# A change to a kernel

A Trainium2 kernel in raw Bass. Each change is traced through the code before it is run; then its result is given, and at the end why.

## The inputs

From the reference program:

~~~python
D_MODEL = 1024
BATCH = 1
SEQ = 512
DEPTH = 1
CHUNK = 64
EPS = 1e-6
D_RNN = 1024
RNN_BLOCKS = 8
RNN_BW = D_RNN // RNN_BLOCKS
CONV_W = 4
RG_C = 8.0
GLA_HEADS = 4
GLA_DK = 128
GLA_DV = 256
GLA_RANK = 16
GLA_TAU = 16.0
N_EXPERTS = 128
TOP_K = 8
D_EXPERT = 256
D_SHARED = 256
ROUTED_SCALE = 2.5
MOE_BLOCK = 64
IN_SPLITS = (D_RNN, D_RNN, GLA_HEADS * GLA_DK, GLA_HEADS * GLA_DK, GLA_HEADS * GLA_DV, GLA_HEADS * GLA_DV, GLA_RANK, D_MODEL, D_MODEL)
N_IN = 2 * D_RNN + 2 * GLA_HEADS * GLA_DK + 2 * GLA_HEADS * GLA_DV + GLA_RANK + 2 * D_MODEL
kernel_name = 'hybrid_rglru_gla_moe_adaln_encoder'
_drawn_inputs = setup_inputs
def setup_inputs(seed: int = 0) -> dict:
    key = jax.random.key(seed)
    ks = jax.random.split(key, 32)
    L, D = DEPTH, D_MODEL
    def nrm(k, shape, scale):
        return jax.random.normal(k, shape, jnp.float32) * scale
    def gain(k, shape):
        return 1.0 + 0.02 * jax.random.normal(k, shape, jnp.float32)
    a_pow = jax.random.uniform(ks[12], (L, D_RNN), jnp.float32, minval=0.9, maxval=0.999)
    a0 = a_pow ** (1.0 / RG_C)
    rg_lambda = jnp.log(a0) - jnp.log1p(-a0)
    return {
        'x': nrm(ks[0], (BATCH, SEQ, D), 1.0),
        'c': nrm(ks[1], (BATCH, D), 1.0),
        'ada_w': nrm(ks[2], (L, D, 6 * D), 0.5 * D ** -0.5),
        'ada_b': nrm(ks[3], (L, 6 * D), 0.02),
        'norm1_g': gain(ks[4], (L, D)),
        'w_in': nrm(ks[5], (L, D, N_IN), D ** -0.5),
        'conv_w': nrm(ks[6], (L, CONV_W, D_RNN), CONV_W ** -0.5),
        'conv_b': nrm(ks[7], (L, D_RNN), 0.02),
        'rg_wa': nrm(ks[8], (L, RNN_BLOCKS, RNN_BW, RNN_BW), RNN_BW ** -0.5),
        'rg_ba': nrm(ks[9], (L, D_RNN), 0.02),
        'rg_wx': nrm(ks[10], (L, RNN_BLOCKS, RNN_BW, RNN_BW), RNN_BW ** -0.5),
        'rg_bx': nrm(ks[11], (L, D_RNN), 0.02),
        'rg_lambda': rg_lambda,
        'gla_w_up': nrm(ks[13], (L, GLA_RANK, GLA_HEADS * GLA_DK), GLA_RANK ** -0.5),
        'gla_b_up': nrm(ks[14], (L, GLA_HEADS * GLA_DK), 0.02),
        'gla_norm_g': gain(ks[15], (L, GLA_HEADS, GLA_DV)),
        'w_branch_a': nrm(ks[16], (L, D_RNN, D), D_RNN ** -0.5),
        'w_branch_b': nrm(ks[17], (L, GLA_HEADS * GLA_DV, D), (GLA_HEADS * GLA_DV) ** -0.5),
        'w_out': nrm(ks[18], (L, D, D), D ** -0.5),
        'norm2_g': gain(ks[19], (L, D)),
        'router_w': nrm(ks[20], (L, D, N_EXPERTS), D ** -0.5),
        'router_b': nrm(ks[21], (L, N_EXPERTS), 0.01),
        'exp_w_gu': nrm(ks[22], (L, N_EXPERTS, D, 2 * D_EXPERT), D ** -0.5),
        'exp_w_down': nrm(ks[23], (L, N_EXPERTS, D_EXPERT, D), D_EXPERT ** -0.5),
        'shared_w_gu': nrm(ks[24], (L, D, 2 * D_SHARED), D ** -0.5),
        'shared_w_down': nrm(ks[25], (L, D_SHARED, D), D_SHARED ** -0.5),
        'final_g': gain(ks[26], (D,)),
    }
def setup_inputs(seed=0):
    import zlib
    import numpy as np
    out = dict(_drawn_inputs(seed))
    spreads = {}
    factors = {'norm1_g': 3.348,
     'rg_ba': 49.061,
     'rg_bx': 37.958,
     'gla_b_up': 7.915,
     'gla_norm_g': 22.325,
     'final_g': 7.63,
     'conv_b': 4.903,
     'norm2_g': 6.638,
     'router_b': 4.176}
    for name, (base, spread) in spreads.items():
        noise = np.random.default_rng([zlib.crc32(name.encode()), seed]).standard_normal(out[name].shape)
        drawn = base * np.exp(spread * noise) if base else spread * noise
        out[name] = __import__('jax').numpy.asarray(drawn.astype(out[name].dtype))
    for name, factor in factors.items():
        out[name] = (out[name] * factor).astype(out[name].dtype)
    return out
~~~

## The kernel

This version passes the check below. Parts that the changes do not touch are left out, as marked.

~~~python
from contextlib import ExitStack
import concourse.bass as bass
from concourse import mybir
ALU = mybir.AluOpType
ACT = mybir.ActivationFunctionType
F32 = mybir.dt.float32
F32R = mybir.dt.float32r
BF16 = mybir.dt.bfloat16
U32 = mybir.dt.uint32
AX_X = mybir.AxisListType.X
P = 128
T = 512
TT = T // P
D = 1024
KT = D // P
NC = 512
CHUNK = 64
NCHUNK = T // CHUNK
HEADS = 4
DK = 128
DV = 256
RANK = 16
RNN_BLOCKS = 8
CONV_W = 4
RG_C = 8.0
EPS = 1e-6
E = 128
# ... lines 28 to 36 stand in the diff
ADA_AFTER = {("ya", 0): (4, 5), ("ga", 1): (6, 7), ("ya", 1): (8, 9), ("out", 0): (10, 11)}
PIECES = 4
PK = KT // PIECES
SPLITS = 5
# ... lines 41 to 79 left out
def layer_program(nc, x, c, ada_w, ada_b, norm1_g, w_in, conv_w, conv_b, rg_wa, rg_ba, rg_wx, rg_bx,
# ... lines 81 to 86 left out
    with ExitStack() as ctx:
        def sb(name, shape, dt=F32, where=ctx):
            return where.enter_context(nc.sbuf_tensor(name, shape, dt))
        def sem(name):
            return ctx.enter_context(nc.semaphore(name))
        psum = ctx.enter_context(nc.psum_tensor("psum", [P, BANKS, NC], F32))
        u2_dram = nc.dram_tensor("u2_rows", (T, D), F32, kind="Internal").ap()
        sum_dram = nc.dram_tensor("expert_sum", (T + P, D), F32, kind="Internal").ap()
        x_tok = sb("x_tok", [P, TT, D])
        ident = sb("ident", [P, P])
# ... lines 97 to 99 left out
        iota_row = sb("iota_row", [P, P])
        block_start = sb("block_start", [P, TABLE])
# ... lines 102 to 104 left out
        stat = sb("stat", [P, 8])
        rstd = sb("rstd", [P, 8])
        mods = sb("mods", [P, 8, NC])
        g2_row = mods[:, 6:8, :].rearrange("p a b -> p (a b)")
        row_a = sb("row_a", [P, D])
        tmp_tok = sb("tmp_tok", [P, 2, D])
# ... lines 111 to 117 stand in the diff
        w_hi = sb("w_hi", [P, SPLITS, PK, NC], F32R, mix)
        w_lo = sb("w_lo", [P, SPLITS, PK, NC], F32R, mix)
        raw_part = ExitStack()
        oT = sb("oT", [P, KT, T], F32, raw_part)
        gate_w = sb("gate_w", [P, 2, RNN_BLOCKS, P], F32, raw_part)
        raw_part.close()
        o_hi = sb("o_hi", [P, KT, T], F32R, mix)
        o_lo = sb("o_lo", [P, KT, T], F32R, mix)
# ... lines 126 to 129 left out
        er = x_tok[:, 0:2].rearrange("p t (a n) -> p (t a) n", a=2)
        qT = x_tok[:, 2:4].rearrange("p t (a n) -> p (t a) n", a=2)
# ... lines 132 to 140 left out
        t1, t2 = tmp_tok[:, 1, 0:T], tmp_tok[:, 1, T:2 * T]
# ... lines 142 to 144 left out
        c_col = sb("c_col", [P, KT], F32, mix)
        decay = sb("decay", [P, HEADS, NCHUNK], F32, mix)
        later = sb("later", [P, P], F32, mix)
        in_chunk = sb("in_chunk", [P, 2], F32, mix)
# ... lines 149 to 177 stand in the diff
        expert_of = mods[0:1, 2, 0:TABLE].bitcast(U32)
        live_of = mods[0:1, 3, 0:TABLE].bitcast(U32)
        pick = scores[:, 0:2].bitcast(BF16).rearrange("p a (b n) -> p (a b) n", b=2)
# ... lines 181 to 199 stand in the diff
        act_emptied = sem("act_emptied")
        dve_emptied = sem("dve_emptied")
        act_own = sem("act_own")
# ... lines 203 to 209 left out
        piece_in = [sem(f"piece_in{p}") for p in range(PIECES)]
# ... lines 211 to 222 left out
        sums1, sums2, sums3 = [sem(f"sums{i}") for i in (1, 2, 3)]
# ... lines 224 to 243 left out
        nb_ready = sem("nb_ready")
        over_ready = sem("over_ready")
        tables_ready = sem("tables_ready")
# ... lines 247 to 267 stand in the diff
        scattered = sem("scattered")
        experts_done = sem("experts_done")
        found = sem("found")
        add_ready = sem("add_ready")
        step_done = sem("step_done")
        sum_started = sem("sum_started")
        h2_res = sem("h2_res")
        sum_in = sem("sum_in")
        out_ready = sem("out_ready")
        stored = sem("stored")
        def bank(name):
            return psum[:, J[name] % BANKS, :]
# ... lines 280 to 307 left out
        S = {name: n for n, name in enumerate(split_names)}
# ... lines 309 to 315 left out
        def split_hi(act, name):
            for p in range(PIECES):
                act.wait_ge(piece_in[p], 16 * (C[name] + 1))
                before = PIECES * S[name] + p - SPLITS
                if before >= 0:
                    m, q = divmod(before, PIECES)
                    if q < PIECES - 1:
                        act.wait_ge(split_used, (PIECES - 1) * m + q + 1)
                    else:
                        wait_job(act, last_job(split_names[m]))
                act.activation(w_hi[:, place_of(name, p)], raw(p), ACT.Copy).then_inc(hi_ready, 1)
        def split_lo(dve, name):
            for p in range(PIECES):
                at = place_of(name, p)
                dve.wait_ge(hi_ready, PIECES * S[name] + p + 1)
                dve.tensor_tensor(w_lo[:, at], raw(p), w_hi[:, at].bitcast(F32), ALU.subtract).then_inc(pieces_done, 1)
        sgu_w = ring[:, 0]
# ... lines 333 to 340 stand in the diff
        moe_bank = lambda n: psum[:, n, :]
        def live_blocks(eng, ask=True):
            with eng.Fori(0, SPANS) as span:
                live_span = eng.value_load(live_of[0:1, bass.ds(span * (SPAN * UNROLL), 1)], min_val=0, max_val=1)
                with eng.If(live_span > 0):
                    with eng.Fori(0, SPAN) as group:
                        i = span * SPAN + group
                        for s in range(UNROLL):
                            b = i * UNROLL + s
                            if not ask:
                                yield i, s, b
                                continue
                            live = eng.value_load(live_of[0:1, bass.ds(b, 1)], min_val=0, max_val=1)
                            with eng.If(live > 0):
                                yield i, s, b
                    eng.nop()
        block = ctx.enter_context(nc.Block())
        @block.sync
        def _(sp):
            for n, (name, src) in enumerate(chunks):
                for p in range(PIECES):
                    if n:
                        sp.wait_ge(pieces_done, PIECES * (n - 1) + p + 1)
                    sp.dma_start(raw(p), src[:, PK * p:PK * p + PK]).then_inc(piece_in[p], 16)
            sp.wait_ge(pieces_done, PIECES * len(chunks))
            sp.dma_start(sgu_w, k_major(shared_w_gu[0])).then_inc(shared_in[0], 16)
            sp.wait_ge(m_split, KT)
            sp.dma_start(sdown_w, shared_w_down[0].rearrange("(j p) n -> p j n", p=P)).then_inc(shared_in[1], 16)
# ... lines 369 to 403 stand in the diff
                sp.wait_ge(out_ready, t + 1)
                sp.dma_start(out[0].rearrange("(t p) d -> p t d", p=P)[:, t], x_tok[:, t]).then_inc(stored, 16)
            sp.wait_ge(stored, 16 * TT)
        @block.gpsimd
        def _(pool):
# ... lines 409 to 412 left out
            own(pool.memset(ident[:], 0.0))
# ... lines 414 to 425 left out
            own(pool.iota(iota_row[:], [[1, P]], base=0, channel_multiplier=0, allow_small_or_imprecise_dtypes=True))
            own(pool.iota(block_start[:], [[P, TABLE]], base=0, channel_multiplier=0, allow_small_or_imprecise_dtypes=True))
            own(pool.iota(dummy_row[:], [[0, 1]], base=T + 1, channel_multiplier=1, allow_small_or_imprecise_dtypes=True))
            own(pool.memset(later[CHUNK:P, 0:CHUNK], 0.0))
            pool.nop().then_inc(consts_ready, 1)
            wait_job(pool, ("out", 1, TT - 1))
            pool.memset(xg[:], 0.0).then_inc(xg_zero, 1)
            own(pool.iota(tok_cols[:, :, 0:1], [[0, TT], [0, 1]], base=1, channel_multiplier=1, allow_small_or_imprecise_dtypes=True))
            own(pool.iota(tok_cols[:, :, 1:2], [[P, TT], [0, 1]], base=0, channel_multiplier=0, allow_small_or_imprecise_dtypes=True))
            pool.nop().then_inc(xg_zero, 1)
            for t in range(2):
# ... lines 437 to 468 stand in the diff
            own = Own(act, act_own)
            act.dma_start(c_col[:], c.rearrange("o (k p) -> p (o k)", p=P), allow_slow_non_contiguous=True).then_inc(c_in, 16)
            act.dma_start(x_first, x_rows).then_inc(x_in, 16)
            act.dma_start(vec_rows[CW:CW + 32, :], conv_w[0].rearrange("j (k p) -> (j k) p", p=P)).then_inc(rows_in, 16)
            for at, v in ((CB, conv_b), (BA, rg_ba), (BX, rg_bx), (LAM, rg_lambda)):
                act.dma_start(vec_rows[at:at + 8, :], v.rearrange("o (k p) -> (o k) p", p=P)).then_inc(rows_in, 16)
            act.dma_start(vec_rows[GN:GN + 8, :], gla_norm_g[0].rearrange("h (k p) -> (h k) p", p=P)).then_inc(rows_in, 16)
            act.dma_start(row_a[:], norm1_g.broadcast_to([P, D])).then_inc(small_in, 16)
            act.dma_start(sh1sc1[:].rearrange("p a n -> p (a n)"), ada_b[:, 0:4 * NC].broadcast_to([P, 4 * NC])).then_inc(small_in, 16)
# ... lines 478 to 483 left out
            act.activation(c_col[:], c_col[:], ACT.Silu).then_inc(c_ready, 1)
            act.wait_ge(x_in, 16)
            for t in range(TT):
                if t:
                    act.wait_ge(sums1, t)
                act.activation(tmp_tok[:, 0], x_first[:, t], ACT.Square, accum_out=stat[:, t:t + 1]).then_inc(sums1, 1)
            act.wait_ge(sums1, TT)
            act.wait_ge(consts_ready, 1)
            act.activation(rstd[:, 0:TT], stat[:, 0:TT], ACT.Sqrt, bias=eps[:], scale=1.0 / D).then_inc(roots1, 1)
            act.wait_ge(small_in, 16 * SMALL)
            act.activation(wlr_hi[:], wlr[:], ACT.Copy).then_inc(lr_split, 1)
            for t in range(TT):
                for g in range(2):
                    wait_job(act, ("uT", t, g))
                    act.activation(uT_hi[:, 4 * g:4 * g + 4, t * P:(t + 1) * P], bank(("uT", t, g)).rearrange("p (k n) -> p k n", k=4), ACT.Copy).then_inc(u_hi, 1)
            split_hi(act, ("v", 0))
            wait_job(act, "lr")
            act.activation(lrT[0:RANK, :], bank("lr")[0:RANK, :], ACT.Copy).then_inc(act_emptied, 1)
# ... lines 502 to 588 left out
            for gate, y in (("gb", "yb"), ("ga", "ya")):
                for j in range(KT):
# ... lines 591 to 600 left out
                    if j == 3:
                        if gate == "ga":
                            act.wait_ge(hg_split, KT)
                            act.dma_start(mods[:].rearrange("p a n -> p (a n)"), ada_b[:, 4 * NC:12 * NC].broadcast_to([P, 8 * NC])).then_inc(mods_in, 16)
                        split_hi(act, (gate, 1))
                if gate == "gb":
                    split_hi(act, ("ga", 0))
                    wait_job(act, ("yb", KT - 1))
                    for j in range(KT):
                        act.wait_ge(gated, j + 1)
                        act.activation(o_hi[:, j], hgT[:, j], ACT.Copy).then_inc(hg_hi, 1)
            wait_job(act, ("ga", KT - 1))
            for j in range(KT):
# ... lines 614 to 616 left out
                act.activation(uT_hi[:, j], mT[:, j], ACT.Copy).then_inc(m_hi, 1)
            split_hi(act, ("out", 1))
            act.dma_start(row_a[:], norm2_g.broadcast_to([P, D])).then_inc(n2_in, 16)
            act.wait_ge(h_res, TT)
            wait_emptied(act, ("ada", 11))
            act.dma_start(router[:], k_major(router_w[0])).then_inc(router_in, 16)
# ... lines 623 to 629 stand in the diff
                act.wait_ge(u2_ready, t + 1)
                act.dma_start(u2_dram.rearrange("(t p) d -> p t d", p=P)[:, t], tmp_tok[:, t % 2]).then_inc(u2_out[t % 2], 16)
                for g in range(2):
                    wait_job(act, ("u2T", t, g))
                    act.activation(u2T[:, 4 * g:4 * g + 4, t * P:(t + 1) * P], bank(("u2T", t, g)).rearrange("p (k n) -> p k n", k=4), ACT.Copy).then_inc(act_emptied, 1)
            for t in range(TT):
                wait_job(act, ("router", t))
                act.activation(scores[:, t], bank(("router", t))[:, 0:E], ACT.Sigmoid).then_inc(act_emptied, 1)
            act.dma_start(row_a[:], final_g.rearrange("(o d) -> o d", o=1).broadcast_to([P, D])).then_inc(fg_in, 16)
            for t in range(TT):
# ... lines 640 to 642 left out
                act.activation(sgate, bank(("sgu", t))[:, 0:DE], ACT.Silu).then_inc(sgate_ready, 1)
            for t in range(TT):
                wait_job(act, ("shT", t))
                act.activation(shT[:, :, t * P:(t + 1) * P], bank(("shT", t))[:, 0:2 * P].rearrange("p (j n) -> p j n", j=2), ACT.Copy).then_inc(act_emptied, 1)
            for n in range(2):
                for t in range(TT):
                    wait_job(act, ("sdown", n, t))
# ... lines 650 to 687 stand in the diff
        def _(dve):
            own = Own(dve, dve_own)
            tt, ts, stt = dve.tensor_tensor, dve.tensor_scalar, dve.scalar_tensor_tensor
# ... lines 691 to 693 left out
            def ada_sum(i, acc):
# ... lines 695 to 697 left out
                for p in range(PIECES):
                    dve.wait_ge(piece_in[p], 16 * (c0 + 1))
                    if p:
                        dve.wait_ge(pieces_done, PIECES * c0 + p)
# ... lines 702 to 705 left out
                    stt(acc, raw(p)[:, 1], c_col[:, PK * p + 1:PK * p + 2], acc, ALU.mult, ALU.add).then_inc(pieces_done, 1)
            def ada_row(i, row):
                wait_job(dve, ("ada", i))
                tt(row, bank(("ada", i)), row, ALU.add).then_inc(dve_emptied, 1)
# ... lines 710 to 720 left out
            def u_lo(t):
                for g in range(2):
                    dve.wait_ge(u_hi, 2 * t + g + 1)
                    at = uT_lo[:, 4 * g:4 * g + 4, t * P:(t + 1) * P]
# ... lines 725 to 963 left out
            ts(sel[:, 0], bank("bstart_row")[:, 0:E], float(P), 1.0, ALU.mult, ALU.add).then_inc(dve_emptied, 1)
            wait_emptied(dve, "bstart_row")
            ts(over[:], block_start[:], n_col[:, 3:4], None, ALU.is_ge).then_inc(over_ready, 1)
# ... lines 967 to 979 left out
            ts(expert_row[:, 0:TABLE], bank("table")[0:1, 0:TABLE], float(E - 1), None, ALU.min).then_inc(dve_emptied, 1)
# ... lines 981 to 983 left out
            own(tt(fresh_row[:, 1:TABLE], expert_row[:, 1:TABLE], expert_row[:, 0:TABLE - 1], ALU.not_equal))
            own.settle()
            own(tt(fresh_row[:, 0:TABLE], fresh_row[:, 0:TABLE], live_row, ALU.mult))
            own.settle()
            own(dve.tensor_copy(fresh_of, fresh_row[:, 0:TABLE]))
            own.settle()
            own(dve.tensor_tensor_scan(live_row, fresh_row[:, 0:TABLE], fresh_row[:, 0:TABLE], -1.0, ALU.add, ALU.bypass))
            own.settle()
            own(dve.tensor_copy(order_of, live_row))
            dve.wait_ge(xg_zero, 2)
            own(dve.tensor_copy(pick_cols[:, :, 0:2], tok_cols[:]))
            own.settle()
            dve.nop().then_inc(tables_ready, 1)
            def pick_rows(n):
# ... lines 998 to 1007 stand in the diff
                dve.wait_ge(found, 4 * n + 1)
                stt(got[:, 5:6], got[:, 0:1], -1.0, got[:, 1:2], ALU.add, ALU.add).then_inc(found, 1)
                dve.wait_ge(found, 4 * n + 2)
                stt(got[:, 6:7], got[:, 5:6], 0.0, dummy_row[:], ALU.is_lt, ALU.mult).then_inc(found, 1)
# ... lines 1012 to 1052 stand in the diff
                own(own2)
                own.settle()
                tt(x_tok[:, t], x_tok[:, t], sum_tok[:, t], ALU.add).then_inc(h2_res, 1)
            dve.wait_ge(fg_in, 16)
            for t in range(TT):
# ... lines 1058 to 1060 left out
                stt(x_tok[:, t], x_tok[:, t], rstd[:, t:t + 1], row_a[:], ALU.mult, ALU.mult).then_inc(out_ready, 1)
        @block.tensor
        def _(pe):
# ... lines 1064 to 1069 left out
            def product(name, lhs, rhs, dst=None, tiles=KT):
                start_job(name)
                dst = bank(name) if dst is None else dst
                for k in range(tiles):
                    mm = pe.matmul(dst, lhs(k), rhs(k), start=(k == 0), stop=(k == tiles - 1))
                end_job(mm)
            def turn(name, src, tiles):
                start_job(name)
                for i, k in enumerate(tiles):
                    mm = pe.transpose(bank(name)[:, i * P:(i + 1) * P], src(k), ident[:])
                end_job(mm)
            def split_jobs(name, names, acts_hi, acts_lo, tokens_out):
                for j, job in enumerate(names):
                    start_job(job)
                    cols = slice(j * P, (j + 1) * P)
                    for k in range(KT):
# ... lines 1086 to 1088 left out
                        at = place_of(name, p)
                        for n, (w, acts) in enumerate(((w_hi, acts_hi), (w_hi, acts_lo), (w_lo, acts_hi))):
                            lhs, rhs = w[:, at, k % PK], acts[:, k]
                            lhs, rhs = (rhs[:, cols], lhs) if tokens_out else (lhs[:, cols], rhs)
                            mm = pe.matmul(bank(job), lhs, rhs, start=(k == 0 and n == 0), stop=(k == KT - 1 and n == 2))
# ... lines 1094 to 1117 left out
            for k in range(KT):
                for n, (w, acts) in enumerate(((wlr_hi, uT_hi), (wlr_hi, uT_lo), (wlr_lo, uT_hi))):
                    mm = pe.matmul(bank("lr")[0:RANK, :], w[:, k], acts[:, k], start=(k == 0 and n == 0), stop=(k == KT - 1 and n == 2))
# ... lines 1121 to 1130 left out
            for h in range(HEADS):
                for t in range(TT):
                    at = h * NCHUNK + 2 * t
                    mm = pe.matmul(bank("tot")[:, at:at + 2], la[:, t, h * DK:(h + 1) * DK], in_chunk[:], start=True, stop=True)
# ... lines 1135 to 1137 left out
            for n in range(NCHUNK + 1):
                if n < NCHUNK:
                    t, lo = n // 2, (n % 2) * CHUNK
                    wait_emptied(pe, ("k", t))
                    for g in range(2):
                        start_job(("kv", n, g))
                        for h in range(2 * g, 2 * g + 2):
                            mm = pe.matmul(bank(("kv", n, g))[:, (h % 2) * DV:(h % 2 + 1) * DV], er[lo:lo + CHUNK, t, h * DK:(h + 1) * DK],
                                           v_tok[lo:lo + CHUNK, t, h * DV:(h + 1) * DV], start=True, stop=True)
                        end_job(mm)
                if n >= 1:
# ... lines 1149 to 1152 left out
                    for j in range(KT):
                        mm = pe.matmul(bank(("o", m))[:, j * CHUNK:(j + 1) * CHUNK], state[:, m % 2, j // 2, (j % 2) * P:(j % 2 + 1) * P],
# ... lines 1155 to 1198 left out
            for t in range(TT):
                for i in range(t + 1):
                    mm = pe.matmul(bank("pos")[:, t * E:(t + 1) * E], tri[:] if i == t else ones_b[:], mask_b[:, i], start=(i == 0), stop=(i == t))
            end_job(mm)
            pe.wait_ge(nb_ready, 1)
            product("bstart_col", lambda k: tri[:], lambda k: nb_rep[:, 0:1], dst=bank("bstart_col")[:, 0:1], tiles=1)
            product("bstart_row", lambda k: nb_rep[:], lambda k: tri[:], dst=bank("bstart_row")[:, 0:E], tiles=1)
            pe.wait_ge(over_ready, 1)
            product("table", lambda k: ones_b[:, 0:1], lambda k: over[:], dst=bank("table")[0:1, 0:TABLE], tiles=1)
# ... lines 1208 to 1210 left out
            pe.wait_ge(shared_in[1], 16)
            wait_emptied(pe, ("shT", TT - 1))
            for n in range(2):
# ... lines 1214 to 1264 stand in the diff
def kernel(**inputs):
    import numpy as _np
    import concourse.bacc as _bacc
    from concourse import mybir as _mybir
# ... lines 1269 to 1275 left out
    result = nc.dram_tensor("result", (1, T, D), _mybir.dt.float32, kind="ExternalOutput").ap()
# ... lines 1277 to 1279 left out
~~~

## The check

Each version is built for the chip and then run in the instruction-level simulator with its race detector on. The run must end, and the outputs must be finite and agree with the reference within bounds. A version can fail by a data race, a semaphore race, a deadlock, NaN or inf, wrong values, a read of memory that it has not written, or a refusal by the build. The simulator fills memory that was never written with NaN and refuses most reads of bytes that still belong to an earlier tile.

## Change 1, to the kernel above

~~~diff
--- before.py
+++ after.py
@@ -28,9 +28,11 @@
 TOP_K = 8
 DE = 256
 MOE_BLOCKS = (T * TOP_K - E) // P + E
-UNROLL, SPAN = 3, 6
+UNROLL, SPAN = 4, 4
 SPANS = -(-MOE_BLOCKS // (UNROLL * SPAN))
-TABLE = SPANS * SPAN * UNROLL + UNROLL
+AHEAD = 3
+TABLE = SPANS * SPAN * UNROLL + 2 * UNROLL
+HALVES = 3
 ROUTED_SCALE = 2.5
 BANKS = 8
 W_RX, W_RG, W_Q, W_K, W_V, W_OG, W_LR, W_GA, W_GB = 0, 1024, 2048, 2560, 3072, 4096, 5120, 5136, 6160
@@ -111,7 +113,11 @@
         ring_place = ExitStack()
         ring = sb("ring", [P, 2, KT, NC], F32, ring_place)
         ring_place.close()
-        gu_hi = sb("gu_hi", [P, 2, KT, 2 * DE], F32R)
+        ew_place = ExitStack()
+        ew_hi = sb("ew_hi", [P, 2, 2 * HALVES, D], F32R, ew_place)
+        ew_place.close()
+        mix_floor = ExitStack()
+        sb("mix_floor", [P, 2 * KT, NC], F32, mix_floor)
         mix = ExitStack()
         uT_hi = sb("uT_hi", [P, KT, T], F32R, mix)
         uT_lo = sb("uT_lo", [P, KT, T], F32R, mix)
@@ -149,29 +155,33 @@
         state = tmp_tok[:, :, :].rearrange("p s (h v) -> p s h v", h=HEADS)
         CW, CB, BA, BX, LAM, GN = 0, 32, 40, 48, 56, 64
         mix.close()
+        mix_floor.close()
         moe = ExitStack()
-        gu_lo = sb("gu_lo", [P, 2, KT, 2 * DE], F32R, moe)
-        gu_raw = sb("gu_raw", [P, KT, 2 * DE], F32, moe)
-        w_dn = sb("w_dn", [P, UNROLL, 2, D], F32, moe)
+        sb("under_ew_hi", [P, 2, 2 * HALVES, D], F32, moe)
+        ew_lo = sb("ew_lo", [P, 2, 2 * HALVES, D], F32R, moe)
+        ew_raw = sb("ew_raw", [P, 2 * HALVES, D], F32, moe)
         rows_place = ExitStack()
         u2T = sb("u2T", [P, KT, T], F32, rows_place)
         rows_place.close()
-        xT_hi = sb("xT_hi", [P, KT, P], F32R, moe)
-        xT_lo = sb("xT_lo", [P, KT, P], F32R, moe)
-        over_rest = sb("over_rest", [P, KT, P * 2], F32, moe)
-        xg = sb("xg", [P, UNROLL, D], F32, moe)
-        xT = sb("xT", [P, KT, P], F32, moe)
-        y_rows = sb("y_rows", [P, D], F32, moe)
-        router = sb("router", [P, KT, E], F32, moe)
+        xT_hi = sb("xT_hi", [P, 2, KT, P], F32R, moe)
+        xT_lo = sb("xT_lo", [P, 2, KT, P], F32R, moe)
+        xg = sb("xg", [P, 2, D], F32, moe)
+        y_rows = tmp_tok
+        w_left = ew_raw[:, 3, 0:TT * E].rearrange("p (t e) -> p t e", t=TT)
+        router = ew_raw[:, 4].rearrange("p (k e) -> p k e", k=KT)
+        square = ew_raw[:, 5]
         bias_row = sb("bias_row", [P, E], F32, moe)
         scores = sb("scores", [P, TT, E], F32, moe)
         sel = sb("sel", [P, TT, E], F32, moe)
         slot = sb("slot", [P, TT, E], F32, moe)
+        hT_place = ExitStack()
+        hT_hi = sb("hT_hi", [P, 2, P], F32R, hT_place)
+        hT_lo = sb("hT_lo", [P, 2, P], F32R, hT_place)
+        hT_place.close()
         mask = sb("mask", [P, TT, E], F32, moe)
         mask_b = sb("mask_b", [P, TT, E], BF16, moe)
         top8 = sb("top8", [P, TT, TOP_K], F32, moe)
         w3 = sb("w3", [P, TT, E, 3], BF16, moe)
-        w_left = sb("w_left", [P, TT, E], F32, moe)
         n_col = sb("n_col", [P, 8], F32, moe)
         nb_rep = sb("nb_rep", [P, P], BF16, moe)
         over = sb("over", [P, TABLE], BF16, moe)
@@ -181,19 +191,19 @@
         pick_cols = sb("pick_cols", [P, TT, 5], BF16, moe)
         tok_cols = sb("tok_cols", [P, TT, 2], F32, moe)
         got = sb("got", [P, 8], F32, moe)
+        rel = sb("rel", [P, TT, 1], F32, moe)
         row_idx = sb("row_idx", [P, UNROLL, 1], U32, moe)
         order_of = mods[0:1, 4, 0:TABLE].bitcast(U32)
         fresh_of = mods[0:1, 5, 0:TABLE].bitcast(U32)
-        add_idx = sb("add_idx", [P, UNROLL, 1], U32, moe)
+        add_idx = sb("add_idx", [P, 2, 1], U32, moe)
         live_count = sb("live_count", [1, 1], U32, moe)
         row_w = sb("row_w", [P, UNROLL], F32, moe)
         gate_h = sel[:, 0:2].rearrange("p a n -> p (a n)")
         h_tok = sel[:, 2:4].rearrange("p a n -> p (a n)")
-        hT = mask[:, 0:2]
-        live_row = xT[0:1, 0:2].rearrange("p a n -> p (a n)")[:, 0:TABLE]
-        expert_row = xT[0:1, 2:4].rearrange("p a n -> p (a n)")
-        fresh_row = xT[0:1, 4:6].rearrange("p a n -> p (a n)")
-        sgate = xT[:, 0:2].rearrange("p a n -> p (a n)")
+        live_row = square[0:1, 0:TABLE]
+        expert_row = square[0:1, 256:512]
+        fresh_row = square[0:1, 512:768]
+        sgate = square[:, 0:DE]
         sum_tok = u2T[:, :, :].rearrange("p (t a) n -> p t (a n)", a=2)
         moe.close()
         job_done = sem("job_done")
@@ -247,21 +257,22 @@
         sgate_ready = sem("sgate_ready")
         sh_ready = sem("sh_ready")
         xg_zero = sem("xg_zero")
-        w_loaded = [sem(f"w_loaded{s}") for s in range(UNROLL)]
+        rel_ready = sem("rel_ready")
         pick_ready = sem("pick_ready")
         idx_psum = sem("idx_psum")
         idx_ready = sem("idx_ready")
-        gathered = [sem(f"gathered{s}") for s in range(UNROLL)]
+        gathered = [sem(f"gathered{s}") for s in range(2)]
         xT_psum = sem("xT_psum")
         xT_ready = sem("xT_ready")
         xT_hi_ready = sem("xT_hi_ready")
-        gu_in = [sem(f"gu_in{p}") for p in range(PIECES)]
-        gu_hi_ready = sem("gu_hi_ready")
-        gu_split = sem("gu_split")
+        ew_in = [sem(f"ew_in{p}") for p in range(HALVES)]
+        ew_hi_ready = sem("ew_hi_ready")
+        ew_split = sem("ew_split")
         gu_done = sem("gu_done")
         silu_done = sem("silu_done")
         h_ready = sem("h_ready")
         hT_psum = sem("hT_psum")
+        hT_hi_ready = sem("hT_hi_ready")
         hT_ready = sem("hT_ready")
         y_psum = sem("y_psum")
         y_ready = sem("y_ready")
@@ -333,8 +344,19 @@
         sdown_w = ring[:, 1, 0:4].rearrange("p (j a) n -> p j (a n)", j=2)
         sh_tok = ring[:, 1, 4:6].rearrange("p a (t n) -> p (a t) n", n=DE)
         shT = ring[:, 1, 6:8]
-        expert_gu = exp_w_gu[0].rearrange("e (p k) f -> e p k f", k=KT)
-        expert_dn = exp_w_down[0].rearrange("e (j p) n -> e p j n", p=P)
+        expert_gu = exp_w_gu[0].rearrange("e (p k) f -> e p (k f)", k=KT)
+        expert_dn = exp_w_down[0].rearrange("e (p j) n -> e p (j n)", j=2)
+        def ew_source(e, p):
+            one = expert_gu[bass.ds(e, 1), :, 2 * D * p:2 * D * p + 2 * D] if p < 2 else expert_dn[bass.ds(e, 1)]
+            return one.rearrange("o p n -> p (o n)")
+        def ew_place_of(w, order, p):
+            return w[:, bass.ds(order % 2, 1), 2 * p:2 * p + 2].rearrange("p o c n -> p (o c n)")
+        def ew_raw_of(p):
+            return ew_raw[:, 2 * p:2 * p + 2].rearrange("p c n -> p (c n)")
+        def gu_of(w, order, k):
+            return w[:, bass.ds(order % 2, 1), k // 2, k % 2 * NC:k % 2 * NC + NC].rearrange("p o n -> p (o n)")
+        def dn_of(w, order, j, g):
+            return w[:, bass.ds(order % 2, 1), 4 + j, g * NC:g * NC + NC].rearrange("p o n -> p (o n)")
         x_rows = x[0].rearrange("(t p) d -> p t d", p=P)
         SMALL = 5
         GU, HT, IDX, Y0 = 2, 3, 4, 5
@@ -369,35 +391,14 @@
             wait_job(sp, ("out", 1, TT - 1))
             wait_emptied(sp, ("out", 1, TT - 1))
             sp.wait_ge(tables_ready, 1)
-            def load_down(b, s, done=None):
-                live = sp.value_load(live_of[0:1, bass.ds(b, 1)], min_val=0, max_val=1)
-                with sp.If(live > 0):
-                    e = sp.value_load(expert_of[0:1, bass.ds(b, 1)], min_val=0, max_val=E - 1)
-                    fresh = sp.value_load(fresh_of[0:1, bass.ds(b, 1)], min_val=0, max_val=1)
-                    order = sp.value_load(order_of[0:1, bass.ds(b, 1)], min_val=0, max_val=E)
-                    place = order % UNROLL
-                    if done is not None:
-                        sp.wait_ge(y_psum, done)
-                    sp.dma_start(w_dn[:, bass.ds(place, 1)].rearrange("p o j n -> p (o j) n"), expert_dn[bass.ds(e, 1)].rearrange("o p j n -> p (o j) n"),
-                                 cond=fresh > 0, bounds_check="skip_entire_dma").then_inc(w_loaded[s], 16)
-            def load_gu(b, first=False):
+            for i, s, b in live_blocks(sp, ask=False):
                 fresh = sp.value_load(fresh_of[0:1, bass.ds(b, 1)], min_val=0, max_val=1)
                 with sp.If(fresh > 0):
                     e = sp.value_load(expert_of[0:1, bass.ds(b, 1)], min_val=0, max_val=E - 1)
                     order = sp.value_load(order_of[0:1, bass.ds(b, 1)], min_val=0, max_val=E)
-                    for p in range(PIECES):
-                        if not first:
-                            sp.wait_ge(gu_split, order * PIECES + p + 1)
-                        sp.dma_start(gu_raw[:, PK * p:PK * p + PK], expert_gu[bass.ds(e, 1), :, PK * p:PK * p + PK].rearrange("o p k f -> p (o k) f")).then_inc(gu_in[p], 16)
-            load_gu(0, first=True)
-            load_down(0, 0)
-            load_gu(1)
-            load_down(1, 1)
-            load_gu(2)
-            load_down(2, 2)
-            for i, s, b in live_blocks(sp, ask=False):
-                load_gu(b + UNROLL)
-                load_down(b + UNROLL, s, 2 * b + 4)
+                    for p in range(HALVES):
+                        sp.wait_ge(ew_split, order * HALVES + p + 1)
+                        sp.dma_start(ew_raw_of(p), ew_source(e, p)).then_inc(ew_in[p], 16)
             sp.wait_ge(experts_done, 1)
             sp.dma_start(sum_tok, sum_dram[0:T].rearrange("(t p) d -> p t d", p=P)).then_inc(sum_in, 16)
             for t in range(TT):
@@ -437,32 +438,36 @@
                 pool.wait_ge(u2_out[t % 2], 32)
             pool.wait_ge(sum_started, 16)
             pool.wait_ge(xg_zero, 1)
-            pool.dma_start(sum_dram[T:T + P], xg[:, 0]).then_inc(scattered, 16)
-            pool.wait_ge(scattered, 16)
+            for s in range(2):
+                pool.dma_start(sum_dram[T:T + P], xg[:, 0]).then_inc(scattered, 16)
+                pool.wait_ge(scattered, 16 * s + 16)
             pool.wait_ge(tables_ready, 1)
             def step(n):
                 if not isinstance(n, int) or n > 0:
                     pool.wait_ge(step_done, n)
                 pool.tensor_tensor(step_word[:], ones[0:1, 0:1], ones[0:1, 0:1], ALU.mult).then_inc(step_done, 1)
-            def gather(b, s, n):
-                pool.wait_ge(idx_ready, b + 1)
-                step(n)
-                pool.indirect_dma_start(xg[:, s], None, u2_dram, bass.IndirectOffsetOnAxis(row_idx[:, s], 0),
-                                        bounds_check=T - 1, oob_is_err=False).then_inc(gathered[s], 16)
+            def gather(n, s, at):
+                pool.wait_ge(idx_ready, n + 1)
+                step(at)
+                pool.indirect_dma_start(xg[:, s % 2], None, u2_dram, bass.IndirectOffsetOnAxis(row_idx[:, s], 0),
+                                        bounds_check=T - 1, oob_is_err=False).then_inc(gathered[s % 2], 16)
             gather(0, 0, 0)
             gather(1, 1, 1)
+            pool.wait_ge(xT_psum, 1)
+            gather(2, 2, 2)
             for i, s, b in live_blocks(pool):
-                pool.wait_ge(xT_psum, 2 * b + 2)
-                gather(b + 2, (s + 2) % UNROLL, 2 * b + 2)
-                pool.wait_ge(scattered, 16 * b + 16)
-                pool.wait_ge(y_ready, 2 * b + 4)
+                pool.wait_ge(xT_psum, b + 2)
+                gather(b + AHEAD, (s + AHEAD) % UNROLL, 2 * b + 3)
+                pool.wait_ge(scattered, 16 * b + 32)
+                pool.wait_ge(y_ready, b + 2)
                 pool.wait_ge(add_ready, b + 1)
-                step(2 * b + 3)
-                pool.indirect_dma_start(sum_dram, bass.IndirectOffsetOnAxis(add_idx[:, s], 0), y_rows[:], None,
+                step(2 * b + 4)
+                pool.indirect_dma_start(sum_dram, bass.IndirectOffsetOnAxis(add_idx[:, s % 2], 0), y_rows[:, s % 2], None,
                                         compute_op=ALU.add, bounds_check=T + P - 1, oob_is_err=True).then_inc(scattered, 16)
             live_n = pool.value_load(live_count[0:1, 0:1], min_val=1, max_val=MOE_BLOCKS)
-            pool.wait_ge(scattered, 16 * live_n + 16)
-            pool.wait_ge(step_done, 2 * live_n + 2)
+            pool.wait_ge(scattered, 16 * live_n + 32)
+            pool.wait_ge(step_done, 2 * live_n + 3)
+            pool.wait_ge(xT_ready, live_n + 2)
             pool.tensor_tensor(step_word[:], ones[0:1, 0:1], ones[0:1, 0:1], ALU.mult).then_inc(experts_done, 1)
         @block.scalar
         def _(act):
@@ -623,7 +628,7 @@
             act.dma_start(bias_row[:], router_b.broadcast_to([P, E])).then_inc(router_in, 16)
             for t in range(TT):
                 act.wait_ge(h_res, TT + t + 1)
-                act.activation(xT[:].rearrange("p k n -> p (k n)"), x_tok[:, t], ACT.Square, accum_out=stat[:, 4 + t:5 + t]).then_inc(sums2, 1)
+                act.activation(square, x_tok[:, t], ACT.Square, accum_out=stat[:, 4 + t:5 + t]).then_inc(sums2, 1)
                 act.wait_ge(sums2, t + 1)
                 act.activation(rstd[:, 4 + t:5 + t], stat[:, 4 + t:5 + t], ACT.Sqrt, bias=eps[:], scale=1.0 / D).then_inc(roots2, 1)
             for t in range(TT):
@@ -650,38 +655,46 @@
                     act.activation(sum_tok[:, t, n * NC:(n + 1) * NC], bank(("sdown", n, t)), ACT.Copy).then_inc(act_emptied, 1)
             wait_emptied(act, ("sdown", 1, TT - 1))
             act.dma_start(sum_dram[0:T].rearrange("(t p) d -> p t d", p=P), sum_tok).then_inc(sum_started, 16)
-            def turned_rows(n):
-                for g in range(2):
-                    act.wait_ge(xT_psum, 2 * n + 1 + g)
-                    act.activation(xT_hi[:, 4 * g:4 * g + 4], moe_bank(g).rearrange("p (k n) -> p k n", k=4), ACT.Copy).then_inc(xT_hi_ready, 1)
-            def expert_hi(n):
+            def rows_hi(n, s):
+                act.wait_ge(xT_psum, n + 1)
+                act.activation(xT_hi[:, s % 2].rearrange("p k n -> p (k n)"), psum[:, 0:2, :].rearrange("p g n -> p (g n)"), ACT.Copy).then_inc(xT_hi_ready, 1)
+            def expert_hi(n, pieces):
                 fresh = act.value_load(fresh_of[0:1, bass.ds(n, 1)], min_val=0, max_val=1)
                 with act.If(fresh > 0):
                     order = act.value_load(order_of[0:1, bass.ds(n, 1)], min_val=0, max_val=E)
-                    for p in range(PIECES):
-                        act.wait_ge(gu_in[p], order * 16 + 16)
-                        act.activation(gu_hi[:, bass.ds(order % 2, 1), PK * p:PK * p + PK].rearrange("p o k f -> p (o k) f"),
-                                       gu_raw[:, PK * p:PK * p + PK], ACT.Copy).then_inc(gu_hi_ready, 1)
+                    for p in pieces:
+                        act.wait_ge(ew_in[p], order * 16 + 16)
+                        act.activation(ew_place_of(ew_hi, order, p), ew_raw_of(p), ACT.Copy).then_inc(ew_hi_ready, 1)
+            def silu(n):
+                act.wait_ge(gu_done, n + 1)
+                if not isinstance(n, int) or n:
+                    act.wait_ge(h_ready, n)
+                act.activation(gate_h, moe_bank(GU)[:, 0:DE], ACT.Silu).then_inc(silu_done, 1)
             act.wait_ge(tables_ready, 1)
             act.wait_ge(sum_started, 16)
-            expert_hi(0)
-            expert_hi(1)
-            turned_rows(0)
-            act.nop().then_inc(y_ready, 2)
+            act.nop().then_inc(y_ready, 1)
+            expert_hi(0, (0, 1))
+            rows_hi(0, 0)
+            rows_hi(1, 1)
+            expert_hi(0, (2,))
+            expert_hi(1, (0,))
+            silu(0)
+            expert_hi(1, (1,))
             for i, s, b in live_blocks(act):
-                act.wait_ge(gu_done, b + 1)
-                act.wait_ge(h_ready, b + 1)
-                act.activation(gate_h, moe_bank(GU)[:, 0:DE], ACT.Silu).then_inc(silu_done, 1)
-                turned_rows(b + 1)
-                expert_hi(b + 2)
+                act.wait_ge(hT_psum, b + 1)
+                act.activation(hT_hi[:].rearrange("p j n -> p (j n)"), moe_bank(HT)[:, 0:2 * P], ACT.Copy).then_inc(hT_hi_ready, 1)
+                rows_hi(b + 2, s)
+                expert_hi(b + 1, (2,))
+                expert_hi(b + 2, (0,))
+                silu(b + 1)
+                expert_hi(b + 2, (1,))
                 act.wait_ge(idx_ready, b + 1)
                 act.wait_ge(scattered, 16 * b + 16)
-                for g in range(2):
-                    act.wait_ge(y_psum, 2 * b + 3 + g)
-                    act.activation(y_rows[:, g * NC:(g + 1) * NC], moe_bank(Y0 + g), ACT.Copy, scale=row_w[:, s:s + 1]).then_inc(y_ready, 1)
+                act.wait_ge(y_psum, b + 1)
+                act.activation(y_rows[:, s % 2], psum[:, Y0:Y0 + 2, :].rearrange("p g n -> p (g n)"), ACT.Copy, scale=row_w[:, s:s + 1]).then_inc(y_ready, 1)
             for t in range(TT):
                 act.wait_ge(h2_res, t + 1)
-                act.activation(xT[:].rearrange("p k n -> p (k n)"), x_tok[:, t], ACT.Square, accum_out=stat[:, t:t + 1]).then_inc(sums3, 1)
+                act.activation(square, x_tok[:, t], ACT.Square, accum_out=stat[:, t:t + 1]).then_inc(sums3, 1)
                 act.wait_ge(sums3, t + 1)
                 act.activation(rstd[:, t:t + 1], stat[:, t:t + 1], ACT.Sqrt, bias=eps[:], scale=1.0 / D).then_inc(roots3, 1)
         @block.vector
@@ -998,10 +1011,10 @@
                 e = dve.value_load(expert_of[0:1, bass.ds(n, 1)], min_val=0, max_val=E - 1)
                 if not isinstance(n, int) or n:
                     dve.wait_ge(idx_psum, n)
-                for t in range(TT):
-                    own_loop = ts(pick[:, t], iota_row[:], block_start[:, bass.ds(n, 1)], slot[:, t, bass.ds(e, 1)], ALU.add, ALU.is_equal)
-                    own_loop.then_inc(pick_ready, 1)
+                ts(rel[:], slot[:, :, bass.ds(e, 1)], block_start[:, bass.ds(n, 1)], None, ALU.subtract).then_inc(rel_ready, 1)
                 dve.tensor_copy(pick_cols[:, :, 2:5], w3[:, :, bass.ds(e, 1), :].rearrange("p t o w -> p t (o w)")).then_inc(pick_ready, 1)
+                dve.wait_ge(rel_ready, n + 1)
+                tt(pick, iota_row[:].unsqueeze(1).broadcast_to([P, TT, P]), rel[:].broadcast_to([P, TT, P]), ALU.is_equal).then_inc(pick_ready, 1)
             def find_rows(n, s):
                 dve.wait_ge(idx_psum, n + 1)
                 dve.tensor_copy(got[:, 0:5], moe_bank(IDX)[:, 0:5]).then_inc(found, 1)
@@ -1012,41 +1025,47 @@
                 stt(row_w[:, s:s + 1], got[:, 2:3], got[:, 3:4], got[:, 4:5], ALU.add, ALU.add).then_inc(found, 1)
                 dve.wait_ge(found, 4 * n + 4)
                 tt(row_idx[:, s], got[:, 5:6], got[:, 6:7], ALU.add).then_inc(idx_ready, 1)
-            def rows_lo(n):
-                for g in range(2):
-                    dve.wait_ge(xT_hi_ready, 2 * n + 1 + g)
-                    tt(xT_lo[:, 4 * g:4 * g + 4], moe_bank(g).rearrange("p (k n) -> p k n", k=4), xT_hi[:, 4 * g:4 * g + 4].bitcast(F32), ALU.subtract).then_inc(xT_ready, 1)
-            def expert_lo(n):
+            def rows_lo(n, s):
+                dve.wait_ge(xT_hi_ready, n + 1)
+                tt(xT_lo[:, s % 2].rearrange("p k n -> p (k n)"), psum[:, 0:2, :].rearrange("p g n -> p (g n)"),
+                   xT_hi[:, s % 2].rearrange("p k n -> p (k n)").bitcast(F32), ALU.subtract).then_inc(xT_ready, 1)
+            def expert_lo(n, pieces):
                 fresh = dve.value_load(fresh_of[0:1, bass.ds(n, 1)], min_val=0, max_val=1)
                 with dve.If(fresh > 0):
                     order = dve.value_load(order_of[0:1, bass.ds(n, 1)], min_val=0, max_val=E)
-                    for p in range(PIECES):
-                        dve.wait_ge(gu_hi_ready, order * PIECES + p + 1)
-                        at = (slice(None), bass.ds(order % 2, 1), slice(PK * p, PK * p + PK))
-                        tt(gu_lo[at].rearrange("p o k f -> p (o k) f"), gu_raw[:, PK * p:PK * p + PK],
-                           gu_hi[at].rearrange("p o k f -> p (o k) f").bitcast(F32), ALU.subtract).then_inc(gu_split, 1)
-            dve.nop().then_inc(h_ready, 1)
-            dve.nop().then_inc(gu_split, PIECES)
-            for n in range(2):
+                    for p in pieces:
+                        dve.wait_ge(ew_hi_ready, order * HALVES + p + 1)
+                        tt(ew_place_of(ew_lo, order, p), ew_raw_of(p), ew_place_of(ew_hi, order, p).bitcast(F32), ALU.subtract).then_inc(ew_split, 1)
+            def gated_up(n):
+                dve.wait_ge(silu_done, n + 1)
+                if not isinstance(n, int) or n:
+                    dve.wait_ge(hT_psum, n)
+                tt(h_tok, gate_h, moe_bank(GU)[:, DE:2 * DE], ALU.mult).then_inc(h_ready, 1)
+            dve.nop().then_inc(ew_split, HALVES)
+            for n in range(AHEAD):
                 pick_rows(n)
                 find_rows(n, n)
-            pick_rows(2)
-            expert_lo(0)
-            expert_lo(1)
-            rows_lo(0)
+            pick_rows(AHEAD)
+            expert_lo(0, (0, 1))
+            rows_lo(0, 0)
+            rows_lo(1, 1)
+            expert_lo(0, (2,))
+            expert_lo(1, (0,))
+            gated_up(0)
+            expert_lo(1, (1,))
             for i, s, b in live_blocks(dve):
-                dve.wait_ge(silu_done, b + 1)
-                dve.wait_ge(hT_psum, b + 1)
-                tt(h_tok, gate_h, moe_bank(GU)[:, DE:2 * DE], ALU.mult).then_inc(h_ready, 1)
-                dve.wait_ge(hT_psum, b + 2)
-                dve.wait_ge(y_psum, 2 * b + 2)
-                dve.tensor_copy(hT, moe_bank(HT)[:, 0:2 * P].rearrange("p (j n) -> p j n", j=2)).then_inc(hT_ready, 1)
-                rows_lo(b + 1)
-                dve.wait_ge(y_ready, 2 * b + 2)
-                dve.tensor_copy(add_idx[:, s], row_idx[:, s]).then_inc(add_ready, 1)
-                find_rows(b + 2, (s + 2) % UNROLL)
-                expert_lo(b + 2)
-                pick_rows(b + 3)
+                dve.wait_ge(hT_hi_ready, b + 1)
+                tt(hT_lo[:].rearrange("p j n -> p (j n)"), moe_bank(HT)[:, 0:2 * P], hT_hi[:].rearrange("p j n -> p (j n)").bitcast(F32), ALU.subtract).then_inc(hT_ready, 1)
+                dve.wait_ge(y_ready, b + 1)
+                find_rows(b + AHEAD, (s + AHEAD) % UNROLL)
+                dve.wait_ge(scattered, 16 * b + 16)
+                dve.tensor_copy(add_idx[:, s % 2], row_idx[:, s]).then_inc(add_ready, 1)
+                rows_lo(b + 2, s)
+                pick_rows(b + AHEAD + 1)
+                expert_lo(b + 1, (2,))
+                expert_lo(b + 2, (0,))
+                gated_up(b + 1)
+                expert_lo(b + 2, (1,))
             dve.wait_ge(sum_in, 16)
             for t in range(TT):
                 own2 = tt(sum_tok[:, t], sum_tok[:, t], g2_row, ALU.mult)
@@ -1214,51 +1233,55 @@
                 for t in range(TT):
                     product(("sdown", n, t), lambda k: shT[:, k, t * P:(t + 1) * P], lambda k: sdown_w[:, k, n * NC:(n + 1) * NC], tiles=2)
             def find(n):
-                pe.wait_ge(pick_ready, 5 * n + 5)
+                pe.wait_ge(pick_ready, 2 * n + 2)
                 if not isinstance(n, int) or n:
                     pe.wait_ge(idx_ready, n)
                 for t in range(TT):
                     mm = pe.matmul(moe_bank(IDX)[:, 0:5], pick[:, t], pick_cols[:, t], start=(t == 0), stop=(t == TT - 1))
                 mm.then_inc(idx_psum, 1)
-            def turn_rows(n, s, uses, tiles=range(KT)):
-                pe.wait_ge(gathered[s], uses)
-                for k in tiles:
-                    mm = pe.transpose(moe_bank(k // 4)[:, (k % 4) * P:(k % 4 + 1) * P], xg[:, s, bass.ds(k, P, KT)], ident[:])
-                    if k % 4 == 3:
-                        mm.then_inc(xT_psum, 1)
+            def turn_rows(n, s, uses):
+                pe.wait_ge(gathered[s % 2], uses)
+                if not isinstance(n, int) or n:
+                    pe.wait_ge(xT_ready, n)
+                for k in range(KT):
+                    mm = pe.transpose(moe_bank(k // 4)[:, (k % 4) * P:(k % 4 + 1) * P], xg[:, s % 2, bass.ds(k, P, KT)], ident[:])
+                mm.then_inc(xT_psum, 1)
+            def gate_up(n, s, order):
+                pe.wait_ge(xT_ready, n + 1)
+                pe.wait_ge(ew_split, order * HALVES + HALVES + 2)
+                for k in range(KT):
+                    for m, (w, rows) in enumerate(((ew_hi, xT_hi), (ew_lo, xT_hi), (ew_hi, xT_lo))):
+                        mm = pe.matmul(moe_bank(GU), rows[:, s % 2, k], gu_of(w, order, k),
+                                       start=(k == 0 and m == 0), stop=(k == KT - 1 and m == 2))
+                mm.then_inc(gu_done, 1)
             pe.wait_ge(act_emptied, emptied_by.count("act"))
             pe.wait_ge(dve_emptied, emptied_by.count("dve"))
             pe.wait_ge(tables_ready, 1)
-            pe.nop().then_inc(hT_psum, 1)
-            pe.nop().then_inc(y_psum, 2)
-            find(0)
-            find(1)
+            for n in range(AHEAD):
+                find(n)
             turn_rows(0, 0, 16)
+            turn_rows(1, 1, 16)
+            first = pe.value_load(order_of[0:1, 0:1], min_val=0, max_val=E)
+            gate_up(0, 0, first)
             for i, s, b in live_blocks(pe):
                 order = pe.value_load(order_of[0:1, bass.ds(b, 1)], min_val=0, max_val=E)
-                place, gu_place = bass.ds(order % UNROLL, 1), bass.ds(order % 2, 1)
-                pe.wait_ge(xT_ready, 2 * b + 2)
-                pe.wait_ge(gu_split, order * PIECES + 2 * PIECES)
-                for k in range(KT):
-                    for n, (w, rows) in enumerate(((gu_hi, xT_hi), (gu_lo, xT_hi), (gu_hi, xT_lo))):
-                        mm = pe.matmul(moe_bank(GU), rows[:, k], w[:, gu_place, k].rearrange("p o n -> p (o n)"),
-                                       start=(k == 0 and n == 0), stop=(k == KT - 1 and n == 2))
-                mm.then_inc(gu_done, 1)
-                after = (s + 1) % UNROLL, 16 * i + 16 + 16 * ((s + 1) // UNROLL)
-                turn_rows(b + 1, *after, tiles=range(6))
-                pe.wait_ge(h_ready, b + 2)
+                after = pe.value_load(order_of[0:1, bass.ds(b + 1, 1)], min_val=0, max_val=E)
+                pe.wait_ge(h_ready, b + 1)
                 for j in range(2):
-                    mm = pe.transpose(moe_bank(HT)[:, j * P:(j + 1) * P], h_tok[:, j * P:(j + 1) * P], ident[:])
+                    mm = pe.transpose(moe_bank(HT)[:, j * P:(j + 1) * P], h_tok[:, bass.ds(j, P, 2)], ident[:])
                 mm.then_inc(hT_psum, 1)
-                turn_rows(b + 1, *after, tiles=range(6, KT))
-                find(b + 2)
+                find(b + AHEAD)
+                turn_rows(b + 2, s, 16 * (2 * i + (s + 2) // 2) + 16)
+                gate_up(b + 1, s + 1, after)
                 pe.wait_ge(hT_ready, b + 1)
-                pe.wait_ge(w_loaded[s], 16 * i + 16)
-                pe.wait_ge(y_ready, 2 * b + 2)
+                pe.wait_ge(ew_split, order * HALVES + 2 * HALVES)
+                pe.wait_ge(y_ready, b + 1)
                 for g in range(2):
                     for j in range(2):
-                        mm = pe.matmul(moe_bank(Y0 + g), hT[:, j], w_dn[:, place, j, g * NC:(g + 1) * NC].rearrange("p o n -> p (o n)"), start=(j == 0), stop=(j == 1))
-                    mm.then_inc(y_psum, 1)
+                        for m, (w, rows) in enumerate(((ew_hi, hT_hi), (ew_lo, hT_hi), (ew_hi, hT_lo))):
+                            mm = pe.matmul(moe_bank(Y0 + g), rows[:, j], dn_of(w, order, j, g),
+                                           start=(j == 0 and m == 0), stop=(j == 1 and m == 2))
+                mm.then_inc(y_psum, 1)
 _INS = ["x", "c", "ada_w", "ada_b", "norm1_g", "w_in", "conv_w", "conv_b", "rg_wa", "rg_ba", "rg_wx", "rg_bx",
         "rg_lambda", "gla_w_up", "gla_b_up", "gla_norm_g", "w_branch_a", "w_branch_b", "w_out", "norm2_g",
         "router_w", "router_b", "exp_w_gu", "exp_w_down", "shared_w_gu", "shared_w_down", "final_g"]
~~~

### Trace

1. The hunks in order.
 - Constants: UNROLL 4, SPAN 4, AHEAD 3, HALVES 3, larger TABLE.
 - SBUF: `ew_hi` is placed over `ring`, `mix_floor` is a spacer, `ew_lo` and `ew_raw` hold gate-up and down weights. `xT_hi`/`xT_lo`/`xg` get two slots. `y_rows` is `tmp_tok`. `w_left`, `router` and `square` lie in `ew_raw`. `hT_hi`/`hT_lo` share the place of `mask`. `rel` is new and `add_idx` has 2 slots.
 - Semaphores: `ew_in`, `ew_hi_ready`, `ew_split`, `rel_ready`, `hT_hi_ready`; two `gathered`.
 - Views: `ew_source`, `gu_of`, `dn_of`.
 - SP: one load loop. Pool: gathers 3 ahead, two dump-row writes.
 - ACT/DVE: split of rows, weights and hT; `pick_rows` by subtraction. PE: gate-up one block ahead, split down product.

2. Table. MOE_BLOCKS = 31 + 128 = 159, SPANS = ceil(159/16) = 10, TABLE = 168. The largest index is `pick_rows(b + 4)` = 163. `live_row` uses 168 of 256 columns before `expert_row`. In bounds.

3. Space. From the ring's base, old: 32 (gu_hi over ring) + 32 + 16 + 24 + 4 + 4 + 8 + 12 + 4 + 4 + 4 = 144 KiB before `bias_row`. New: 48 + 48 + 24 + 8 + 8 + 8 = 144 KiB, and `w_left` (2 KiB) is gone. `mix` still begins at 32 KiB. No growth that matters.

4. Does SP overwrite `router`, `w_left`, `square` or `sgate` in `ew_raw` too early? SP loads after `sp.wait_ge(tables_ready, 1)`. DVE uses of `w_left` and `sgate` must lie before the printed tail that ends in that nop. The last DVE readers of a live `sgate` precede `live_row`, which already shared those columns. `router` is read by PE before masks exist. `square` is next written after `h2_res`, when every load has been consumed. Closed by the tables_ready wait, as far as printed lines go.

5. `router` and `square` sit at 112–120 KiB, over `o_hi` (104–120). ACT loads `router` after `h_res` TT and `ada` 11; `o_hi` fed branch products ahead of "out". `xg` moves to 136–144 KiB, where lines 132–140 put tiles that are not shown; its memset follows `wait_job(pool, ("out", 1, TT - 1))`. Whether some ada accumulator is still read there cannot be told from the printed lines. It stays a residual risk.

6. `ew_hi` (0–48) covers `ring` with `sdown_w` and `shT`. ACT writes it after evacuating the last sdown bank and waiting `sum_started`. `xT_hi`/`xT_lo` cover exactly the 16 KiB of `u2T`/`sum_tok`; the same wait covers the outgoing DMA.

7. Weight layout. `(p k) f -> p (k f)` gives 4096 floats: pieces 0 and 1 fill chunks 0–3, and k lies at chunk k//2, offset k%2·512, as in `gu_of`. xg is turned with stride KT, feature 8p+k. Down: row 2p+j at chunk 4+j; `h_tok[:, bass.ds(j, P, 2)]` gives feature 2p+j. They match.

8. `ew_split`. Nop adds 3. SP for order 0 waits 1, 2, 3; order 1, piece 0 waits 4 = expert 0's piece 0 split. `gate_up` waits 3·order + 5 = pieces 0 and 1; the down product waits 3·order + 6. ACT and DVE visit 0,1,2 of expert 0, then 0,1 of expert 1, then in trip b piece 2 of b+1 and pieces 0,1 of b+2. That is sequential in every case, repeated experts included, because non-fresh blocks skip.

9. May piece 0 of block b+2 overwrite the slot order(b), while y(b) has not run? It touches chunks 0–1 only; gate_up(b) ended before turn_rows(b+2), and ACT passed `xT_psum` b+3. Down chunks of b+1 overwrite order(b-1); y(b-1) precedes that same turn on PE. MATMULs start and complete in program order by the Trainium skill's TensorE page. DVE follows through `xT_hi_ready`.

10. Rows. turn_rows(n) waits `xT_ready` n, so banks 0–1 are read out. `xg[n%2]`: gather(b+3) waits `xT_psum` b+2, the turn of b+1. `gathered` count for n = b+2 is 16·(n//2)+16: b=0 gives 32, b=1 gives 32 on the other semaphore, b=5 (i=1, s=1) gives 64. Only one gather per semaphore is in flight. `xT_hi` slot b%2 is rewritten after gate_up(b).

11. GU bank: gate_up(b+1) follows `h_ready` b+1; silu(n) waits `h_ready` n; gated_up(n) waits `hT_psum` n. HT bank: transposes of b wait `h_ready` b+1, and gated_up(b) follows hT_lo(b-1) on DVE, itself behind ACT's `hT_hi_ready`. `hT_hi` is overwritten only after `hT_psum` b+1, later than y(b-1). Banks 5–6: PE waits `y_ready` b+1, that is the copy of y(b-1). No two engines meet in a bank.

12. Scatter. Two dump writes bring `scattered` to 32. Pool waits 16b+32 before scatter b. ACT and DVE wait 16b+16, which means scatter b-2 has ended, freeing `y_rows[s % 2]` and `add_idx[s % 2]`. Four `row_idx` slots: find_rows(b+3) reuses block b-1's slot after `hT_hi_ready` b+1 and `y_ready` b+1, past its gather, its add copy and its `row_w` read. The copy of row_idx[b] is covered through gather b, which waited `idx_ready` b+1, then PE and `hT_hi_ready`.

13. `pick_rows`. iota + start == slot becomes iota == slot - start, exact for small integers. `rel` is read after `rel_ready` n+1. Two increments per n match `2 * n + 2`; `idx_psum` n guards the old `pick` and `pick_cols`. The operands are SBUF with broadcast steps of 0, all on VectorE.

14. Cycle? At start DVE needs find(0..2) only; PE turns 0; DVE splits expert 0 and rows 0; PE turns 1; silu(0) follows gate_up(0), which needs ew_split 5, already supplied. In trip b DVE waits `y_ready` b+1; y(b-1) needs gate_up(b), whose rows and pieces were split in DVE trip b-2. find(b+3) needs pick_rows(b+3), made in trip b-1. gather(b+2) is in pool trip b-1, before its scatter, and needs only find_rows(b+2). No wait points forward.

15. Last trip, b = live_n-1. Steps total 3 + 2·live_n, matching `2 * live_n + 3`; `scattered` reaches 16·live_n+32; `xT_ready` live_n+2 is the last rows_lo. gate_up(live_n) precedes the last y_psum, so reloading `sum_tok` is safe. The trailing gather touches only `xg`.

16. Weighing: no fault was found. The riskiest accesses are the aliasing of `router`/`w_left`/`square` under `ew_raw`, closed by `sp.wait_ge(tables_ready, 1)`, and piece 0 of b+2 overwriting a live slot, closed by the `xT_psum` wait in `rows_hi`. The unseen mix tiles under `xg` remain. The forecast is a pass.

Verdict before the run: it passes the check (chance of passing: 82 in 100).

### Result

The version passed the check. It also gave the right result on a Trainium2 chip.

## Why change 1 passed

A near version failed with a data race:

~~~text
RaceCondition: Single-core race (core 0)
WRITE(u2T) without proper synchronization with prior op READ(xT_hi) which is DVE instruction #1553, but this WRITE is only synchronized with DVE instructions through #1552. The current op is SDMA packets on HWDGE queue of SP (qSPDynamicHW) engines 0,1,2,3,4,5,6,7,8,9,10,11,12,13,14,15 (#289 on engine 0).
Prior Instruction I-4444 : DVE TensorTensor wait:S[xT_hi_ready]>=R[DVE_tmp_4418] out=[dt.float32r@xT_lo_set+1024:[[2048, 128], [1, 1024]]] in=[dt.float32@psum_set:[[4096, 128], [1, 1024]], dt.float32@xT_hi_set+1024:[[2048, 128], [1, 1024]]] op=AluOpType.subtract  update:S[xT_ready]++1
[cut]
~~~

From that version to this one:

~~~diff
--- before.py
+++ after.py
@@ -468,4 +468,5 @@
             pool.wait_ge(scattered, 16 * live_n + 32)
             pool.wait_ge(step_done, 2 * live_n + 3)
+            pool.wait_ge(xT_ready, live_n + 2)
             pool.tensor_tensor(step_word[:], ones[0:1, 0:1], ones[0:1, 0:1], ALU.mult).then_inc(experts_done, 1)
         @block.scalar
~~~

`sum_tok` is a view of `u2T`, which is laid over `xT_hi` and `xT_lo`. SP reloads it after `sp.wait_ge(experts_done, 1)`.

In the last trip, b = live_n - 1, DVE runs `rows_lo(b + 2, s)`. This is block live_n + 1, which raises `xT_ready` to live_n + 2. PE waits only for live_n + 1, in `turn_rows` of block live_n + 1 and in `gate_up` of block live_n. Pool's `add_ready` wait also misses it, because that increment now stands before `rows_lo` on DVE. In the kernel before the change, `rows_lo(b + 1)` stood before the `add_ready` copy, so `pool.wait_ge(add_ready, b + 1)` covered the last split.

The line that closes the gap is `pool.wait_ge(xT_ready, live_n + 2)`, ahead of the `experts_done` increment. Without it, the near version's SP DMA writes `u2T` while I-4444, the subtract that reads slot 1 of `xT_hi` and updates `xT_ready`, is unordered. The message puts it as synchronised through DVE #1552, with #1553 as the prior op. The rule comes from the code and the message: the releasing wait must cover the last look-ahead reader.

The trace in hindsight. The forecast was right. Step 15 decided it with "`xT_ready` live_n+2 is the last rows_lo", though it then leaned on `gate_up`, which covers PE's reads only. Step 16 passed over this wait when it named the riskiest accesses.

Step 14 is false in "needs only find_rows(b+2)": Pool also waits `xT_psum` for b + 1, the turn of block b, and `step_done`. No cycle follows. Step 15 is false in "touches only `xg`": the trailing gather also reads `u2_dram` and `row_idx`.

Steps 4 and 5 rested partly on left-out lines. The passing run settles their doubts for the checker, the cycle question included; the chip run gave the right result.

To carry over. When look-ahead work moves behind the increment that used to release a shared buffer, count the last trip's extra stage on each engine. Check that the wait before the buffer's reuse covers that stage.
